# A change to a kernel

A Trainium2 kernel in raw Bass. Each change is traced through the code before it is run; then its result is given, and at the end why.

## The inputs

From the reference program:

~~~python
D_MODEL = 2048
BATCH = 1
SEQ = 256
DEPTH = 1
CHUNK = 64
D_MIX = D_MODEL
D_LRU = D_MIX // 2
N_LRU_HEADS = 8
LRU_HEAD_DIM = D_LRU // N_LRU_HEADS
D_SC = D_MIX - D_LRU
N_SC_GROUPS = 16
SC_GROUP_DIM = D_SC // N_SC_GROUPS
LRU_CONV_W = 4
SC_CONV_W = 3
RG_C = 8.0
D_FF = 5632
EPS = 1e-6
D_IN = 2 * D_LRU + 3 * D_SC
kernel_name = "hybrid_rglru_shortconv_macaron_block"
_drawn_inputs = setup_inputs
def setup_inputs(seed: int = 0) -> dict:
    key = jax.random.key(seed)
    ks = jax.random.split(key, 32)
    f32 = jnp.float32
    def nrm(k, shape, fan_in):
        return jax.random.normal(k, shape, f32) * (fan_in ** -0.5)
    def gain(k, shape):
        return 1.0 + 0.05 * jax.random.normal(k, shape, f32)
    L = DEPTH
    u = jax.random.uniform(ks[20], (L, D_LRU), f32, 0.9, 0.999)
    a0 = u ** (1.0 / RG_C)
    lam = jnp.log(a0) - jnp.log1p(-a0)
    return {
        "x": jax.random.normal(ks[0], (BATCH, SEQ, D_MODEL), f32),
        "ffn1_pre_g": gain(ks[1], (L, D_MODEL)),
        "ffn1_w_gate": nrm(ks[2], (L, D_MODEL, D_FF), D_MODEL),
        "ffn1_w_up": nrm(ks[3], (L, D_MODEL, D_FF), D_MODEL),
        "ffn1_w_down": nrm(ks[4], (L, D_FF, D_MODEL), D_FF),
        "ffn1_post_g": gain(ks[5], (L, D_MODEL)),
        "mix_pre_g": gain(ks[6], (L, D_MODEL)),
        "w_in": nrm(ks[7], (L, D_MODEL, D_IN), D_MODEL),
        "lru_conv_w": nrm(ks[8], (L, LRU_CONV_W, D_LRU), LRU_CONV_W),
        "lru_conv_b": 0.01 * jax.random.normal(ks[9], (L, D_LRU), f32),
        "lru_w_r": nrm(ks[10], (L, N_LRU_HEADS, LRU_HEAD_DIM, LRU_HEAD_DIM), LRU_HEAD_DIM),
        "lru_b_r": 0.01 * jax.random.normal(ks[11], (L, N_LRU_HEADS, LRU_HEAD_DIM), f32),
        "lru_w_i": nrm(ks[12], (L, N_LRU_HEADS, LRU_HEAD_DIM, LRU_HEAD_DIM), LRU_HEAD_DIM),
        "lru_b_i": 0.01 * jax.random.normal(ks[13], (L, N_LRU_HEADS, LRU_HEAD_DIM), f32),
        "lru_lambda": lam,
        "sc_conv_w": nrm(ks[14], (L, SC_CONV_W, D_SC), SC_CONV_W),
        "w_out": nrm(ks[15], (L, D_MIX, D_MODEL), D_MIX),
        "mix_post_g": gain(ks[16], (L, D_MODEL)),
        "ffn2_pre_g": gain(ks[17], (L, D_MODEL)),
        "ffn2_w_gate": nrm(ks[18], (L, D_MODEL, D_FF), D_MODEL),
        "ffn2_w_up": nrm(ks[19], (L, D_MODEL, D_FF), D_MODEL),
        "ffn2_w_down": nrm(ks[21], (L, D_FF, D_MODEL), D_FF),
        "ffn2_post_g": gain(ks[22], (L, D_MODEL)),
    }
def setup_inputs(seed=0):
    import zlib
    import numpy as np
    out = dict(_drawn_inputs(seed))
    spreads = {}
    factors = {'lru_conv_b': 3.309, 'lru_b_r': 64.0, 'lru_b_i': 52.549, 'ffn2_post_g': 3.577}
    for name, (base, spread) in spreads.items():
        noise = np.random.default_rng([zlib.crc32(name.encode()), seed]).standard_normal(out[name].shape)
        drawn = base * np.exp(spread * noise) if base else spread * noise
        out[name] = __import__('jax').numpy.asarray(drawn.astype(out[name].dtype))
    for name, factor in factors.items():
        out[name] = (out[name] * factor).astype(out[name].dtype)
    return out
~~~

## The kernel

This version passes the check below. Parts that the changes do not touch are left out, as marked.

~~~python
import concourse.bass as bass
from concourse import mybir
from contextlib import ExitStack
import math
P = 128
TOK = 2
W = 512
GK = 2
SLOTS = 4
EPS = 1e-6
def hybrid_block_kernel(nc, x, f1_pre, f1_wg, f1_wu, f1_wd, f1_post, mix_pre, w_in, conv_w, conv_b,
                        w_r, b_r, w_i, b_i, lam, sc_w, w_out, mix_post, f2_pre, f2_wg, f2_wu, f2_wd,
# ... lines 13 to 21 left out
    T = TOK * P
    KD, KF = D // P, F // P
# ... lines 24 to 27 left out
    GP, GF = KD // GK, KF // GK
# ... lines 29 to 37 left out
    before, uses, last_use, count = [], [], [None] * SLOTS, [0] * SLOTS
# ... lines 39 to 108 left out
    with ctx:
        def sb(name, shape, dt=f32):
            return ctx.enter_context(nc.sbuf_tensor(name, shape, dt))
        def sem(name):
            return ctx.enter_context(nc.semaphore(name))
        ring_at = (nc.sbuf_base + 31) // 32 * 32
        raw = sb("raw", [P, SLOTS, GK, W])
        w_hi = sb("w_hi", [P, SLOTS, GK, W], f32r)
        w_lo = sb("w_lo", [P, SLOTS, GK, W], f32r)
# ... lines 118 to 149 left out
        hT_hi, hT_lo, o = hT_all[:, 0], hT_all[:, 1], o // 2
        hT32, _ = at("hT32", [P, KF, T], o)
        xf, o = at("xf", [P, n_forms, 2, P], 0, f32r)
        xf32, _ = at("xf32", [P, n_forms, 2, P], 0)
        x32, _ = at("x32", [P, KD, T], o)
        tsum, _ = at("tsum", [P, 2, 3, W], o)
# ... lines 156 to 160 left out
        ring = 4 * SLOTS * GK * W
# ... lines 162 to 175 left out
        d_raw = [over(f"d_raw{n}", [P, 4, W], f32, a) for n, (a, _) in enumerate(d_places)]
        d_lo = [over(f"d_lo{n}", [P, 4, W], f32r, a) for n, (a, _) in enumerate(d_places)]
        d_hi = [over(f"d_hi{n}", [P, 4, W], f32r, a) for n, (_, a) in enumerate(d_places)]
# ... lines 179 to 188 left out
        def ds_before(g):
            return DS[DS.index(g) - 1]
        def kept(c):
            return (hid, hid_x)[c]
        def unit(ring_of, p):
            return ring_of[p % 4 // 2][:, p % 2]
        def half(q):
            return (act_g, act_x) if q[1] % 2 == 0 else (hid, hid_x)
        def product(q, b):
            return half(q)[b // 2][:, b % 2]
        o = 4 * KD * T
        pad = TAPS_A - 1
        xc, o = at("xc", [P, MC, T], o)
        rr, o = at("rr", [P, MC, T], o)
        ii, o = at("ii", [P, MC, T], o)
        gl0, o = at("gl0", [P, MC, T], o)
        gl1, o = at("gl1", [P, MC, T], o)
        xpad, o = at("xpad", [P, MC, pad + T], o)
        assert o <= 4 * KF * T
        o = 4 * KF * T + 4 * KD * T
        aa, o = at("aa", [P, MC, T], o)
        bb, o = at("bb", [P, MC, T], o)
        cc, o = at("cc", [P, MC, T], o)
        yc, o = at("yc", [P, MC, T], o)
        yy, o = at("yy", [P, MC, T], o)
        w_ri, o = at("w_ri", [P, 2, HEADS, P], o)
        gl = (gl0, gl1)
        ps = ctx.enter_context(nc.psum_tensor("ps", [P, 8 * W], f32))
        XP, HD = 4, 6
        def bank(n, width=W, start=0):
            if isinstance(n, int):
                return ps[:, n * W + start:n * W + start + width]
            return ps[:, ds(n * W + start, width)]
        def columns(n, width=W):
            return slice(n * width, n * width + width) if isinstance(n, int) else ds(n * width, width)
        def part(t):
            return slice(t * P, t * P + P)
        raw_full = [sem(f"raw_full{s}") for s in range(SLOTS)]
        hi_ready = sem("hi_ready")
        lo_ready = sem("lo_ready")
        w_used = sem("w_used")
        tok0_done = sem("tok0_done")
        x_in = [sem(f"x_in{k}") for k in range(TOK * NC)]
        table_in = sem("table_in")
        small_a_in, small_b_in = sem("small_a_in"), sem("small_b_in")
        heads_in, gpost_in = sem("heads_in"), sem("gpost_in")
        pool_set = sem("pool_set")
        pads_set = sem("pads_set")
        small_xp = sem("small_xp")
        cst_ready = sem("cst_ready")
        sq_done = sem("sq_done")
        fg_done = sem("fg_done")
        tot_post = sem("tot_post")
        eps_set = sem("eps_set")
        rstd_post = sem("rstd_post")
        resid_new = sem("resid_new")
        blk_xp = sem("blk_xp")
        blk_hi = sem("blk_hi")
        blk_lo = sem("blk_lo")
        blk_sq = sem("blk_sq")
        tot_pre, mean_pre = sem("tot_pre"), sem("mean_pre")
        rstd_pre = sem("rstd_pre")
        silu_done = sem("silu_done")
        hid_done = sem("hid_done")
        hid_xp = sem("hid_xp")
        hT_hi_done = sem("hT_hi_done")
        hT_lo_done = sem("hT_lo_done")
        z_out = sem("z_out")
        z_xp = sem("z_xp")
        z_taken = sem("z_taken")
        step = sem("step")
        lam_neg = sem("lam_neg")
        lam_sig = sem("lam_sig")
        xc_ready = sem("xc_ready")
        head_mm = sem("head_mm")
        head_sig = sem("head_sig")
        tanh_done = sem("tanh_done")
        a_done = sem("a_done")
        sqrt_done = sem("sqrt_done")
        y_ready = sem("y_ready")
# ... lines 269 to 274 stand in the diff
        pair_used = sem("pair_used")
        unit_hi, unit_lo = sem("unit_hi"), sem("unit_lo")
        unit_used = sem("unit_used")
        sums_done = sem("sums_done")
        t_hi_done, t_lo_done = sem("t_hi_done"), sem("t_lo_done")
        bank_done = sem("bank_done")
        m1_out = sem("m1_out")
        evac = sem("evac")
        act_ready = sem("act_ready")
        pair_hid = sem("pair_hid")
        hT_out = sem("hT_out")
        x32_done = sem("x32_done")
        form_sum, form_hi, form_lo = sem("form_sum"), sem("form_hi"), sem("form_lo")
        resid_kept, resid_back = sem("resid_kept"), sem("resid_back")
        d_full = [sem(f"d_full{n}") for n in range(4)]
        d_hi_done, d_lo_done, d_used = sem("d_hi_done"), sem("d_lo_done"), sem("d_used")
        d_sums = sem("d_sums")
        d_b12 = [sem(f"d_b12_{n}") for n in range(2)]
        d_pair = [sem(f"d_pair{n}") for n in range(2)]
        d_u1 = sem("d_u1")
        dsum_hi_done, dsum_lo_done = sem("dsum_hi_done"), sem("dsum_lo_done")
        d_form, d_form_hi, d_form_lo = sem("d_form"), sem("d_form_hi"), sem("d_form_lo")
        n1_done, n1_out = sem("n1_done"), sem("n1_out")
        n6_done, n7_done = sem("n6_done"), sem("n7_done")
        rest_ready = sem("rest_ready")
        rest_added = sem("rest_added")
        kept_out = sem("kept_out")
        pair_done = sem("pair_done")
        def seven(q, p):
            return p in SEVEN[q[1]]
        def d_loaded(f, p):
            loads = [32 if g in DS else 16 for g in range(p % 4, NU, 4)]
            return f * sum(loads) + sum(loads[:p // 4 + 1])
        def pair_sem(f, g):
            return (ds_count(f, g) - 1) % 2
        def d_pair_sum(f, g):
            n = (ND - NF_D) * f + DS.index(g)
            return d_pair[n % 2], 16 * (n // 2 + 1)
        def u1_by_dve(f, g):
            return g >= GF and g in DS
        def u1_count(f, g):
            return NF_D * f + DS.index(g) - (ND - NF_D) + 1
        def d_pairs(f, g):
            return 16 * ((ds_count(f, g) - 1) // 2 + 1)
        def d_count(f, p):
            return NU * f + p + 1
        def ds_count(f, p):
            return ND * f + DS.index(p) + 1
        def unit_count(f, q, p):
            return lin(q, GP, UNITS * f + p + 1)
        def turns(q, a, b):
            it, c = q
            return b if isinstance(it, int) else it * a + b
        def seven_place(q, p):
            return first_seven[q[1]] + SEVEN[q[1]].index(p)
        def seven_count(f, q, p):
            return turns(q, turn_sevens, NS * f + seven_place(q, p) + 1)
        def sums_count(f, q, p, back=0):
            return turns(q, 2 * turn_sevens, 2 * (NS * f + seven_place(q, p) + 1) - back)
        def seven_sem(q, p):
            return seven_place(q, p) % 2
        def pair_count(f, q, p):
            units = [p in SEVEN[c] for c in range(HALVES)]
            return turns(q, 16 * sum(units[1:1 + TURN]), 16 * (sum(units) * f + sum(units[:q[1] + 1])))
        def raw_loads(c, p):
            return [32 if r in SEVEN[c] else 16 for r in range(p % 4, p + 1, 4)]
        def raw_count(f, q, p):
            halves = [sum(raw_loads(c, p % 4 + 4)) for c in range(HALVES)]
            return turns(q, sum(halves[1:1 + TURN]),
                         sum(halves) * f + sum(halves[:q[1]]) + sum(raw_loads(q[1], p)))
        def two_back(f, q, p):
            n = seven_place(q, p) - 2
            c = max(c for c in range(HALVES) if first_seven[c] <= n)
            return unit_count(f, (q[0], c), SEVEN[c][n - first_seven[c]])
        BLOCKS = [(0, 0), (0, 1), (1, 0), (1, 1), (0, 2), (0, 3), (1, 2), (1, 3)]
        NBLK = len(BLOCKS)
        CONV_W, CONV_B, B_R, B_I, LAM, SC_W = (
            3 * KD + HEADS * n for n in (0, TAPS_A, TAPS_A + 1, TAPS_A + 2, TAPS_A + 3, TAPS_A + 4))
        HI_FIRST = ("split:0 hi:0 split:1 hi:1 split:2 split:3 hi:2 hi:3 split:4 hi:4 split:5 hi:5 "
                    "split:6 split:7 hi:6 hi:7")
# ... lines 355 to 376 left out
        def _(sync):
# ... lines 378 to 395 left out
            def load_chunk(pl, w, c, js):
                for j in js:
                    load(pl, j, w[:, GK * j:GK * j + GK, columns(c)])
            def ffn(f):
# ... lines 400 to 418 left out
                for g in range(NU):
# ... lines 420 to 426 left out
                    k, b = GK * KK[g], d_raw[d_place(g)]
# ... lines 428 to 433 left out
                    else:
                        sync.dma_start(b.rearrange("p (k n) c -> p k (n c)", k=GK),
                                       w_down[:, k:k + GK, first:first + 2 * W]).then_inc(d_full[g % 4], 16)
                pl = Place(down)
                for j in range(2 * SLOTS):
                    if j < SLOTS:
                        if j % 2 == 0:
                            sync.wait_ge(d_used, d_count(f, NU - 4 + j // 2))
                        sync.dma_start(raw[:, pl.slot(j)], w_down[:, GK * j:GK * j + GK, columns(2)]
                                       ).then_inc(raw_full[pl.slot(j)], 16)
                    else:
                        load(pl, j, w_down[:, GK * (j - SLOTS):GK * (j - SLOTS) + GK, columns(3)])
# ... lines 446 to 450 left out
            def load_half(f, w, q):
                it, c = q
                for p in range(GP):
# ... lines 454 to 466 left out
                    if seven(q, p):
# ... lines 468 to 472 left out
                        sync.dma_start(raw_u[:, B12], w[:, GK * p + 1, cols(1, 1)]).then_inc(pair_raw[p], 16)
                    if q[1] or p >= 4:
                        sync.wait_ge(unit_used, unit_count(f, q, p - 4))
                    if seven(q, p):
                        sync.dma_start(raw_u[:, B21:B22 + 1].rearrange("p n c -> p (n c)"),
                                       w[:, GK * p, cols(0, 2)]).then_inc(unit_raw[p % 4], 16)
                        sync.dma_start(raw_u[:, B11], w[:, GK * p + 1, cols(0, 1)]).then_inc(unit_raw[p % 4], 16)
                    else:
                        sync.dma_start(raw_u.rearrange("p (k n) c -> p k (n c)", k=GK),
                                       w[:, GK * p:GK * p + GK, cols(0, 2)]).then_inc(unit_raw[p % 4], 16)
# ... lines 483 to 505 left out
        def _(pool):
# ... lines 507 to 528 left out
            def forms(f):
                for k, (t, c) in enumerate(BLOCKS):
                    pool.wait_ge(blk_lo, NBLK * 2 * f + k + 1)
                    tiles = slice(MC * c, MC * c + MC)
                    pool.tensor_tensor(x32[:, tiles, part(t)], xT_hi[:, tiles, part(t)].bitcast(f32),
                                       xT_lo[:, tiles, part(t)].bitcast(f32), ALU.add).then_inc(x32_done, 1)
# ... lines 535 to 537 left out
                def tile(p, k, t):
                    return x32[:, 2 * p + k:KD:4, part(t)]
                base = NF * f
                pool.tensor_tensor(form("D1", 0), tile(0, 1, 0), tile(0, 1, 1), ALU.subtract).then_inc(form_sum, 1)
                pool.tensor_tensor(xf32[:, FORM[0, "D2"], 1], x32[:, 0, part(0)], x32[:, 0, part(1)], ALU.subtract
# ... lines 543 to 554 left out
                pool.tensor_tensor(one("S1"), x32[:, 7, part(1)], x32[:, 6, part(1)], ALU.add).then_inc(form_sum, 1)
                pool.wait_ge(form_sum, base + 8)
                pool.tensor_tensor(one("S2"), one("S1"), x32[:, 7, part(0)], ALU.subtract).then_inc(form_sum, 1)
                pool.wait_ge(form_sum, base + 9)
                pool.tensor_tensor(one("S4"), x32[:, 6, part(0)], one("S2"), ALU.subtract).then_inc(form_sum, 1)
            def pair_sum(f, q, p):
                first = W + 2 * W * (q // 2)
                pool.wait_ge(pair_raw[p], pair_count(f, (0, q), p))
                pool.dma_start(unit(u_raw, p)[:, B12], ffn_w[f][q % 2][:, GK * p + 1, first:first + W],
# ... lines 564 to 569 left out
            def down_pairs(f):
                for g in DS:
# ... lines 572 to 575 left out
                    pool.dma_start(d_raw[d_place(g)][:, B12], ffn_w[f][2][:, GK * KK[g] + 1, first:first + W],
# ... lines 577 to 592 left out
        def _(act):
# ... lines 594 to 616 left out
            def block_hi(r, k):
                t, c = BLOCKS[k]
                act.wait_ge(blk_xp, NBLK * r + k + 1)
                for m in range(MC):
                    f = MC * c + m
                    ins = sc.activation(xT_hi[:, f, part(t)], bank(2 * c + t, P, m * P), ACT.Copy,
# ... lines 623 to 643 left out
            def hidden_copy(f, r, src, first, t):
                act.wait_ge(hid_xp, r)
                tiles = slice(first, first + MC) if isinstance(first, int) else ds(first, MC)
                sc.copy(hT32[:, tiles, part(t)], bank(src).rearrange("p (m q) -> p m q", q=P)).then_inc(hT_out, 1)
# ... lines 648 to 742 left out
            def hidden_hi(f, b):
# ... lines 744 to 746 left out
                sc.copy(hT_hi[:, tiles], hT32[:, tiles]).then_inc(hT_hi_done, 1)
# ... lines 748 to 919 left out
        def _(dve):
# ... lines 921 to 951 left out
            def block_lo(r, k):
                t, c = BLOCKS[k]
                dve.wait_ge(blk_hi, NBLK * r + k + 1)
                for m in range(MC):
                    f = MC * c + m
                    ins = ve.scalar_tensor_tensor(out=xT_lo[:, f, part(t)], in0=bank(2 * c + t, P, m * P),
                                                  scalar=cst[:, r * KD + f:r * KD + f + 1],
                                                  in1=xT_hi[:, f, part(t)].bitcast(f32),
# ... lines 960 to 994 left out
            def hidden_lo(f, b):
# ... lines 996 to 999 left out
                ve.tensor_tensor(hT_lo[:, tiles], hT32[:, tiles], hT_hi[:, tiles].bitcast(f32), ALU.subtract
# ... lines 1001 to 1184 left out
            def down_form(f, n, late=False):
                units = D_FORMS[late]
                def tile(k, t):
                    first = GK * (SLOTS + 2 * units.start) + k
                    return hT32[:, first:first + 2 * GK * (units.stop - units.start - 1) + 1:2 * GK, part(t)]
# ... lines 1190 to 1295 left out
                    src = xpad[:, m, first_col + k:first_col + k + T]
                    wk = cst[:, weights + HEADS * k:weights + HEADS * k + 1]
                    if k == 0 and bias is not None:
                        ins = ve.tensor_scalar(dst[:, m], src, wk, bias, ALU.mult, ALU.add)
                    elif k == 0:
                        ins = ve.tensor_scalar(dst[:, m], src, wk, None, ALU.mult)
                    else:
                        ins = ve.scalar_tensor_tensor(out=dst[:, m], in0=src, scalar=wk, in1=dst[:, m],
                                                      op0=ALU.mult, op1=ALU.add)
                    if k == taps - 1 and done is not None:
                        ins.then_inc(done, 1)
                    else:
                        chain(ins)
            def lru_conv(jc, m):
                hd = jc * MC + m
                dve.wait_ge(z_taken, 2 * Z.index(("lru", jc)) + 2)
                if jc:
                    dve.wait_ge(head_mm, MC * jc)
                conv(xc, m, 0, TAPS_A, CONV_W + hd, cst[:, CONV_B + hd:CONV_B + hd + 1], xc_ready)
            def lru(jc, what):
                if what == "ix":
                    dve.wait_ge(head_sig, jc * MC + MC)
                    chain(ve.tensor_tensor(ii[:], ii[:], xc[:], ALU.mult))
                elif what == "b":
                    dve.wait_ge(sqrt_done, jc + 1)
                    chain(ve.scalar_tensor_tensor(out=bb[:], in0=aa[:], scalar=1.0, in1=bb[:],
                                                  op0=ALU.add, op1=ALU.mult))
                    chain(ve.tensor_tensor(bb[:], bb[:], ii[:], ALU.mult))
                elif what[0] == "s":
                    for m in (int(what[1]), int(what[1]) + 1):
                        chain(ve.tensor_tensor_scan(out=yc[:, m], data0=aa[:, m], data1=bb[:, m], initial=0.0,
                                                    op0=ALU.mult, op1=ALU.add))
                else:
                    if jc:
                        dve.wait_ge(y_lo, jc)
                    ve.tensor_tensor(yy[:], yc[:], gl[jc][:], ALU.mult).then_inc(y_ready, 1)
            def z_take(q):
                kind, jc = Z[q]
                if kind not in ("x", "b"):
                    return
                dve.wait_ge(z_xp, q + 1)
                if kind == "x":
                    dve.wait_ge(z_taken, 2 * q)
                elif kind == "b":
                    dve.wait_ge(y_lo, 2 + jc)
                for h in range(2):
                    src = bank(XP + h).rearrange("p (m q) -> p m q", q=T)
                    dst = slice(2 * h, 2 * h + 2)
                    if kind == "x":
                        ve.tensor_tensor(xpad[:, dst, pad:], src, cc[:, dst], ALU.mult).then_inc(z_taken, 1)
                    else:
                        ve.tensor_tensor(yy[:, dst], src, yc[:, dst], ALU.mult).then_inc(z_taken, 1)
                if kind == "b":
                    dve.wait_ge(z_taken, 2 * q + 2)
                    dve.sem_inc(y_ready, 1)
            def short_conv(jc, m):
                ft = jc * MC + m
                dve.wait_ge(z_taken, 2 * Z.index(("x", jc)) + 2)
                dve.wait_ge(y_ready, 2 + jc)
                conv(yc, m, pad + 1 - TAPS_B, TAPS_B, SC_W + ft, None)
            LRU_CONV = {(Z.index(("lru", jc)) + 2, 1 + m): (jc, m) for jc in range(JC) for m in range(MC)}
            LRU = {(5, 0): (0, "ix"),
                   (5, 7): (0, "b"), (6, 0): (0, "s0"), (6, 1): (0, "s2"), (6, 2): (0, "y"),
                   (7, 0): (1, "ix"),
                   (7, 3): (1, "b"), (7, 4): (1, "s0"), (7, 5): (1, "s2"), (7, 6): (1, "y")}
            SHORT = {(7, 7): ((0, 0),), (8, 0): ((0, 1),), (8, 1): ((0, 2),), (8, 2): ((0, 3),),
                     (NZ, 0): ((1, 0),), (NZ, 1): ((1, 1),), (NZ, 2): ((1, 2),), (NZ, 3): ((1, 3),)}
            def mixer_steps(q, j):
                if (q, j) == (1, 4):
                    pre_norm(1)
                if (q, j) in Z_TAKE:
                    z_take(Z_TAKE[q, j])
                if (q, j) in LRU:
                    lru(*LRU[q, j])
                if (q, j) in LRU_CONV:
                    lru_conv(*LRU_CONV[q, j])
                for jc, m in SHORT.get((q, j), ()):
                    short_conv(jc, m)
                if (q, j) in Y_PART:
                    n = Y_PART[q, j]
# ... lines 1376 to 1381 stand in the diff
            ffn(0)
            hand_over(1)
            for q in range(1, NZ):
                for j in range(GP):
                    mixer_steps(q, j)
                    split(Place(starts["in"] + GP * q), j)
            for j in range(GP):
                mixer_steps(NZ, j)
                split(Place(starts["out"]), j)
            summed_chunks(1, starts["out"], GP, 5)
            ffn(1)
            for t in range(TOK):
                add_rest(1, t, NC - 1)
                post_norm(2, t)
                gain_bank(2, NC - 1, t)
                for c in range(NC):
                    update(2, NC * t + c, t, c)
        @block.tensor
        def _(pe):
            te = nc.tensor
            def products(pl, j, hi, lo, kt, t, dst, start, stop):
                s = pl.slot(j)
                for k in range(GK):
                    xh, xl = hi[:, kt + k, part(t)], lo[:, kt + k, part(t)]
                    te.matmul(dst, xh, w_hi[:, s, k], start=start and k == 0, stop=False)
                    te.matmul(dst, xh, w_lo[:, s, k], start=False, stop=False)
                    last = te.matmul(dst, xl, w_hi[:, s, k], start=False, stop=stop and k == GK - 1)
                return last
            def group(pl, j, hi, lo, jk, n_groups, banks):
                pe.wait_ge(lo_ready, pl.count(j))
                for t in range(TOK):
                    last = products(pl, j, hi, lo, GK * jk, t, banks[t], jk == 0, jk == n_groups - 1)
                last.then_inc(w_used, 1)
            def last_groups(pl, j0, hi, lo, n_groups, banks, at_group=None, r=None):
                for t in range(TOK):
                    for j in range(j0, n_groups):
                        if r and t == 1 and j == j0 + 2:
                            block_transpose(r, 0)
                        if t == 0:
                            if at_group:
                                at_group(j)
                            pe.wait_ge(lo_ready, pl.count(j))
                        last = products(pl, j, hi, lo, GK * j, t, banks[t], j == 0, j == n_groups - 1)
                        if t == TOK - 1:
# ... lines 1426 to 1431 stand in the diff
                    pe.wait_ge(resid_new, NBLK * (r - 1) + k + 1)
                else:
                    pe.wait_ge(x_in[k], 16)
                for m in range(MC):
                    last = te.transpose(bank(2 * c + t, P, m * P), resid[:, t, c * W + m * P:c * W + m * P + P],
                                        ident[:])
                last.then_inc(blk_xp, 1)
            def first_chunk(r):
                pl = Place(starts[PHASE[r]])
                def mm(k, h):
                    t, c = BLOCKS[k]
                    j = 2 * c + h
                    pe.wait_ge(lo_ready, pl.count(j))
                    pe.wait_ge(blk_lo, NBLK * r + k + 1)
                    last = products(pl, j, xT_hi, xT_lo, GK * j, t, bank(t), j == 0, j == GP - 1)
# ... lines 1447 to 1454 stand in the diff
                mm(1, 0)
                block_transpose(r, 3)
                mm(1, 1)
                for k in range(2, NBLK):
                    mm(k, 0)
                    if k + 2 < NBLK:
                        block_transpose(r, k + 2)
                    mm(k, 1)
            def summed_chunks(g0, n_groups, r):
                def chunk(pl, n, r=None):
                    banks = (bank(n * 2), bank(n * 2 + 1))
                    for j in range(n_groups - 4):
                        group(pl, j, hT_hi, hT_lo, j, n_groups, banks)
                    last_groups(pl, n_groups - 4, hT_hi, hT_lo, n_groups, banks, r=r)
                with pe.Fori(0, NC - 2) as it:
                    chunk(Place(g0 + n_groups, it, n_groups), it + 1)
                chunk(Place(g0 + (NC - 1) * n_groups), NC - 1, r)
            def hidden_transpose(f, t):
                pe.wait_ge(hid_done, TOK * (f + 1))
                if t:
                    pe.wait_ge(hT_out, ROUNDS * f + t)
                for m in range(MC):
                    last = te.transpose(bank(XB, P, m * P), hid[:, t, m * P:m * P + P], ident[:])
                last.then_inc(hid_xp, 1)
            def pair_transpose(f, q, n, dst):
                t, k = n // 2, n % 2
                pe.wait_ge(pair_hid, lin(q, 1, TOK * PAIRS * f + t - 1))
                if dst == XB:
                    pe.wait_ge(hT_out, lin(q, TOK, ROUNDS * f + n - TOK))
                for m in range(MC):
                    last = te.transpose(bank(dst, P, m * P), half((0, 1))[t][:, k, m * P:m * P + P], ident[:])
                last.then_inc(hid_xp, 1)
            def three(dst, xs, hi, lo, start, stop):
                te.matmul(dst, xs[0], hi, start=start, stop=False)
                te.matmul(dst, xs[0], lo, start=False, stop=False)
                return te.matmul(dst, xs[1], hi, start=False, stop=stop)
            def half_unit(f, q, p):
                c = q[1]
                a12, a22, a11, a21 = ((xT_hi[:, 2 * p + k, part(t)], xT_lo[:, 2 * p + k, part(t)])
                                      for k in range(2) for t in range(2))
                def form(name):
                    n = FORM[p, name]
                    return xf[:, n, 0], xf[:, n, 1]
                def raw_of(b):
                    return unit(u_hi, p)[:, b], unit(u_lo, p)[:, b]
                def plain(m, x1, b1, x2, b2):
                    three(bank(m), x1, *raw_of(b1), c == 0 and p == 0, False)
                    return three(bank(m), x2, *raw_of(b2), False, p == GP - 1)
                pe.wait_ge(unit_lo, unit_count(f, q, p))
                if c == 0 and p < 3:
                    pe.wait_ge(form_lo, NF * f + (2, 4, 7)[p])
                elif c == 1 and p == 3:
                    pe.wait_ge(form_lo, NF * (f + 1))
                if not seven(q, p):
                    end = p == GP - 1
                    last = plain(M3, form("D1"), B12, form("D2"), B22)
                    if end:
                        last.then_inc(bank_done, 1)
                    last = plain(M2, a11, B11, a12, B21)
                    if end:
                        last.then_inc(bank_done, 1)
                    last = plain(M5, a21, B12, a22, B22)
                    if end:
                        last.then_inc(bank_done, 1)
                    last = plain(M4, a21, B11, a22, B21)
                    last.then_inc(unit_used, 1)
                    return
                first, end = p == SEVEN[c][0], p == SEVEN[c][-1]
                emptied = first and c > 0
                done = EVAC * (HALVES * f - 1)
                u = seven_sem(q, p)
                def sum_of(b):
                    return t_hi[u][:, b], t_lo[:, u, b]
                def m1():
                    if emptied:
                        pe.wait_ge(m1_out, lin(q, 1, HALVES * f))
                    last = three(bank(M1), a11, *raw_of(B11), first, end)
                    if end:
                        last.then_inc(bank_done, 1)
                def m5():
# ... lines 1535 to 1571 left out
            def ffn(f):
                up, down = starts[f"up{f + 1}"], starts[f"down{f + 1}"]
                first_chunk(2 * f)
                if f == 0:
                    pe.wait_ge(small_b_in, 16 * 8)
                    te.transpose(bank(7, NB), small_b[:], ident[0:NB, 0:NB]).then_inc(small_xp, 1)
# ... lines 1578 to 1601 left out
            def down_unit(f, g):
                k0, first, last_of_pair = GK * KK[g], g in (0, GF), g == GF - 1
                a12, a22, a11, a21 = ((hT_hi[:, k0 + k, part(t)], hT_lo[:, k0 + k, part(t)])
                                      for k in range(GK) for t in range(TOK))
                b21, b22, b11, b12 = ((d_hi[d_place(g)][:, b], d_lo[d_place(g)][:, b]) for b in (B21, B22, B11, B12))
                def plain(n, x1, b1, x2, b2):
                    three(d_bank(g, n), x1, *b1, first, False)
                    last = three(d_bank(g, n), x2, *b2, False, last_of_pair)
                    if last_of_pair:
                        last.then_inc(pair_done, 1)
                    return last
                pe.wait_ge(d_lo_done, d_count(f, g))
                if g not in DS:
                    plain(N2, a11, b11, a12, b21)
                    plain(N4, a21, b11, a22, b21)
                    plain(N3, a11, b12, a12, b22)
                    three(d_bank(g, N8), a21, *b12, first, False)
                    last = three(d_bank(g, N8), a22, *b22, False, last_of_pair)
                    last.then_inc(d_used, 1)
                    return
                first, end = g in (DS[0], GF + 3), g in (DS[ND - NF_D - 1], DS[-1])
                def form(n):
                    m = (KK[g] - SLOTS) // 2
                    return xg[:, m, n, 0], xg[:, m, n, 1]
                def sum_of(b):
                    return dsum_hi[:, b], dsum_lo[:, b]
                if g == DS[0]:
                    pe.wait_ge(hT_out, ROUNDS * (f + 1))
                    pe.wait_ge(d_form_lo, 8 * f + 4)
                elif g == DS[ND - NF_D - 1]:
                    pe.wait_ge(d_form_lo, 8 * f + 8)
                elif first:
                    pe.wait_ge(fg_done, TOK * NC * 2 * f + 2 * TOK)
                last = three(d_bank(g, N1), a11, *b11, first, end)
                if end and g > GF:
                    last.then_inc(n1_done, 1)
                three(d_bank(g, N2), a12, *b21, False, False)
                three(d_bank(g, N3), form(S4), *b22, False, False)
                three(d_bank(g, N5), form(S1), *b12, first, end)
                pe.wait_ge(dsum_lo_done, ds_count(f, g))
                last = three(d_bank(g, N6), form(S2), *sum_of(U2), first, end)
                if end:
                    last.then_inc(n6_done, 1)
                last = three(d_bank(g, N7), form(D1), *sum_of(V3), first, end)
                if end:
                    last.then_inc(n7_done, 1)
                three(d_bank(g, N4), a22, *sum_of(V4), False, False).then_inc(d_used, 1)
            def down_last(f, pl, r):
                for j in range(SLOTS):
                    pe.wait_ge(lo_ready, pl.count(j))
                    for t in range(TOK):
                        last = products(pl, j, hT_hi, hT_lo, GK * j, t, bank((N2, N4)[t]), False, j == SLOTS - 1)
                    last.then_inc(w_used, 1)
                for t in range(TOK):
                    for j in range(SLOTS, 2 * SLOTS):
                        if r and t == 1 and j == SLOTS + 3:
                            block_transpose(r, 0)
                        if t == 0:
                            pe.wait_ge(lo_ready, pl.count(j))
                        last = products(pl, j, hT_hi, hT_lo, GK * (j - SLOTS), t, bank((N3, N8)[t]), False,
                                        j == 2 * SLOTS - 1)
                        if t == TOK - 1:
                            last.then_inc(w_used, 1)
                    if t == 0:
                        last.then_inc(tok0_done, 1)
            def z_transpose(q):
                pe.wait_ge(z_out, TOK * (q + 1))
                if q:
                    pe.wait_ge(z_taken, 2 * q)
                for t in range(TOK):
                    for m in range(MC):
                        last = te.transpose(bank(XP + m // 2, P, (m % 2) * T + t * P),
                                            hid[:, t, m * P:m * P + P], ident[:])
                last.then_inc(z_xp, 1)
            def head_products(jc, ms):
                for m in ms:
                    hd = jc * MC + m
                    pe.wait_ge(xc_ready, hd + 1)
                    pe.wait_ge(heads_in, 32)
                    if hd >= 2:
                        pe.wait_ge(head_sig, hd - 1)
                    for n in range(2):
                        last = te.matmul(bank(HD + m % 2, T, n * T), w_ri[:, n, hd], xc[:, m],
                                         start=True, stop=True)
# ... lines 1686 to 1691 stand in the diff
            pe.wait_ge(cst_ready, 1)
            ffn(0)
            first_chunk(1)
            for q in range(1, NZ):
                pl = Place(starts["in"] + GP * q)
                if q > 1:
                    pe.wait_ge(z_out, TOK * (q - 1))
                for j in range(GP):
                    group(pl, j, xT_hi, xT_lo, j, GP, (bank(2 * (q % 2)), bank(2 * (q % 2) + 1)))
                    if j == (4 if q == 1 else 3):
                        z_transpose(q - 1)
                    if (q, j) in HEADS_AT:
                        head_products(*HEADS_AT[q, j])
            pl = Place(starts["out"])
            pe.wait_ge(z_out, TOK * (NZ - 1))
            for j in range(4):
                if j % 2 == 0:
                    pe.wait_ge(y_lo, j // 2 + 1)
                group(pl, j, hT_hi, hT_lo, j, GP, (bank(0), bank(1)))
                if j == 1:
                    z_transpose(NZ - 1)
            def y_part(j):
                if j % 2 == 0:
                    pe.wait_ge(y_lo, j // 2 + 1)
            last_groups(pl, 4, hT_hi, hT_lo, GP, (bank(0), bank(1)), y_part)
            pe.wait_ge(head_sig, HEADS)
            summed_chunks(starts["out"], GP, 2)
            ffn(1)
_INS = ["x", "ffn1_pre_g", "ffn1_w_gate", "ffn1_w_up", "ffn1_w_down", "ffn1_post_g", "mix_pre_g", "w_in",
        "lru_conv_w", "lru_conv_b", "lru_w_r", "lru_b_r", "lru_w_i", "lru_b_i", "lru_lambda", "sc_conv_w",
        "w_out", "mix_post_g", "ffn2_pre_g", "ffn2_w_gate", "ffn2_w_up", "ffn2_w_down", "ffn2_post_g"]
def kernel(**inputs):
    import numpy as _np
    import concourse.bacc as _bacc
    from concourse import mybir as _mybir
    from concourse.bass_utils import run_bass_kernel_spmd as _run
    nc = _bacc.Bacc("TRN2", target_bir_lowering=False, num_devices=1)
    arrays, args = {}, []
    for name in _INS:
        a = _np.ascontiguousarray(inputs[name])
        arrays[f"in_{name}"] = a
        args.append(nc.dram_tensor(f"in_{name}", a.shape, _mybir.dt.from_np(a.dtype), kind="ExternalInput").ap())
    shape = tuple(inputs["x"].shape)
    args.append(nc.dram_tensor("out_0", shape, _mybir.dt.float32, kind="ExternalOutput").ap())
    hybrid_block_kernel(nc, *args)
    r = _run(nc, [arrays], core_ids=[0])
    return r.results[0]["out_0"]
~~~

## The check

Each version is built for the chip and then run in the instruction-level simulator with its race detector on. The run must end, and the outputs must be finite and agree with the reference within bounds. A version can fail by a data race, a semaphore race, a deadlock, NaN or inf, wrong values, a read of memory that it has not written, or a refusal by the build. The simulator fills memory that was never written with NaN and refuses most reads of bytes that still belong to an earlier tile.

## Change 1, to the kernel above

~~~diff
--- before.py
+++ after.py
@@ -269,6 +269,7 @@
         y_hi = sem("y_hi")
         y_lo = sem("y_lo")
         stored = sem("stored")
+        idle_set = sem("idle_set")
         unit_raw = [sem(f"unit_raw{n}") for n in range(4)]
         pair_raw = {p: sem(f"pair_raw{p}") for p in SEVEN[1]}
         unit_sum = {p: sem(f"unit_sum{p}") for p in SEVEN[1]}
@@ -1376,6 +1377,7 @@
                     dve.wait_ge(y_hi, n + 1)
                     ve.tensor_tensor(hT_lo[:, MC * n:MC * n + MC, :], yy[:],
                                      hT_hi[:, MC * n:MC * n + MC, :].bitcast(f32), ALU.subtract).then_inc(y_lo, 1)
+            ve.memset(hT_lo[:, 0:GK, :].bitcast(f32), 0.0).then_inc(idle_set, 1)
             dve.wait_ge(small_xp, 1)
             ve.tensor_copy(cst[:, 0:KD], bank(6, KD)).then_inc(cst_ready, 1)
             dve.wait_ge(cst_ready, 1)
@@ -1426,6 +1428,10 @@
                             last.then_inc(w_used, 1)
                     if t == 0:
                         last.then_inc(tok0_done, 1)
+            def idle_products(n):
+                for _ in range(n):
+                    te.matmul(bank(7), hT_lo[:, 0, part(0)], hT_lo[:, 0:GK, :].rearrange("p k n -> p (k n)"),
+                              start=True, stop=True)
             def block_transpose(r, k):
                 t, c = BLOCKS[k]
                 if r:
@@ -1447,8 +1453,11 @@
                     if t == TOK - 1:
                         last.then_inc(w_used, 1)
                 if not r:
+                    idle_products(6)
                     block_transpose(r, 0)
                 block_transpose(r, 1)
+                if not r:
+                    idle_products(5)
                 mm(0, 0)
                 mm(0, 1)
                 block_transpose(r, 2)
@@ -1686,6 +1695,8 @@
                     last.then_inc(head_mm, 1)
             HEADS_AT = {(Z.index(("lru", jc)) + dq, j): (jc, ms) for jc in range(JC)
                         for dq, j, ms in ((2, 6, (0, 1)), (3, 1, (2, 3)))}
+            pe.wait_ge(idle_set, 1)
+            idle_products(5)
             pe.wait_ge(pool_set, 3)
             pe.wait_ge(small_a_in, 16)
             te.transpose(bank(6, KD), small_a[:], ident[0:KD, 0:KD]).then_inc(small_xp, 1)
~~~

### Trace

1. The hunks, in order.
- Hunk 1: adds the semaphore `idle_set`.
- Hunk 2: adds a VectorE `memset` of `hT_lo[:, 0:GK, :]` through an f32 view, incrementing `idle_set`, ahead of `dve.wait_ge(small_xp, 1)`.
- Hunk 3: defines `idle_products(n)`: n matmuls into `bank(7)`, both operands from `hT_lo` tiles 0 and 1, `start=True, stop=True`, no increment.
- Hunk 4: `first_chunk` with r = 0 issues 6 of them before `block_transpose(0, 0)` and 5 after `block_transpose(0, 1)`.
- Hunk 5: TensorE opens with `pe.wait_ge(idle_set, 1)` and 5 of them.

2. Shapes. GK = 2 and T = 256, so the moving operand is [128, 512] and fills `bank(7)`, 512 fp32, exactly one bank. The stationary operand is [128, 128]. `hT_lo = hT_all[:, 1]`, and `hT_lo[:, MC * n:MC * n + MC, :]` in the mixer shows tiles of T columns. The merge `"p k n -> p (k n)"` needs the tile step to equal T; that holds if the hi/lo index is outermost, as `hT_all[:, 1]` indicates. The allocation of `hT_all` is left out.

3. Semaphore. `idle_set` gets one increment and one wait for 1. The memset has no printed wait ahead of it, and VectorE's wait on `small_xp` comes after it, so TensorE's new first wait cannot form a cycle with the transpose that raises `small_xp`. One more semaphore: the printed list comes to roughly 100 to 120 against 256 per core, which leaves room unless much is reserved.

4. First read of the zeroed bytes. All 16 idle matmuls (5 + 6 + 5) follow `pe.wait_ge(idle_set, 1)` in TensorE's stream, and the increment is attached to the memset itself. The reads are ordered after the write, and the products are zero, hence finite.

5. Operand type. `hT_lo` feeds `products` as `xl`, beside `w_hi`, which is f32r, and `hT_hi` is read by VectorE through `.bitcast(f32)`, so both are f32r. Is an f32r matmul operand allowed when its writer used an f32 view? Every printed writer of such a tensor (`block_hi`, `block_lo`, `hidden_hi`, `hidden_lo`, the `y_lo` subtraction) writes it under its f32r type; the new memset is the only printed one that does not. The Trainium skill does not say whether the build refuses this, so the point stays open as a risk, and zero is the same bit pattern under either view.

6. Does another tensor share those bytes early? The `at` layout puts `hT32` and `xf` at offsets inside the same region. `xc` begins at `4 * KD * T` and `aa` at `4 * KF * T + 4 * KD * T`; these match the ends of tiles 0..15 of `hT_hi` and of `hT_lo`, so `hT_lo` starts at `4 * KF * T` = 45056 bytes and tiles 0 and 1 span 45056 to 47104. `xf` starts at 0, and `x32` and `tsum` start where `xf` ends. `x32` is 16384 bytes. For it to reach 45056, `xf` would need more than 28672 bytes, that is more than 28 forms of 1024 bytes. `n_forms` is left out; the `form_lo` waits (2, 4, 7, then NF) and `form_sum` near base + 10 suggest a modest count. `hT32` with `o // 2` is not fully printed.

7. Later writers of `hT_lo` tiles 0 and 1. `forms` on the Pool engine waits on `blk_lo` k + 1, which follows `blk_hi` and `blk_xp`. For k = 0 and 1 this orders it after the first 11 idle matmuls, since the PSUM page of the Trainium skill states that matmuls start and complete in program order, but not after the last 5. That matters only if `x32` overlaps, which step 6 makes unlikely. `hidden_lo` follows `hid_xp` through `hT_out`, far later in TensorE's stream than the last idle matmul.

8. Bank 7. The next printed write is `te.transpose(bank(7, NB), small_b[:], ...)` after `first_chunk(0)`, on the same engine, so it lands after the idle results. Its readers wait on `small_xp`. Do the block transposes use bank 7 meanwhile? They write `bank(2 * c + t)`: block 0 gives bank 0, block 1 gives bank 2, and bank 7 belongs to block 7 (t = 1, c = 3), issued in the loop at k = 5, after all idle matmuls. `cst[:, 0:KD]` is copied from bank 6, a different bank. `start=True` clears bits only in bank 7, where no group is open at that time. A reader of bank 7 in the left-out pre-norm code would already need a TensorE write that is not printed before this point.

9. Weighing. No printed line gives a race, a deadlock or a changed value: the idle results are overwritten before any read. The riskiest new access is the matmul read of `hT_lo` tiles 0 and 1, closed by `pe.wait_ge(idle_set, 1)`. Left open are the f32 writer of an f32r operand and an unseen overlap of those bytes. The forecast is a pass.

Verdict before the run: it passes the check (chance of passing: 66 in 100).

### Result

The version passed the check. It also gave the right result on a Trainium2 chip.

## Why change 1 passed

A near version read memory that it had not written, or went out of bounds:

~~~text
RuntimeError: Attempt to read data for sbuf tensor hT_all_49 (id: 29) accessed memory that's potentially conflicting with
  - hT32_50 (line 148, 
~~~

From that version to this one:

~~~diff
--- before.py
+++ after.py
@@ -1378,5 +1378,5 @@
                     ve.tensor_tensor(hT_lo[:, MC * n:MC * n + MC, :], yy[:],
                                      hT_hi[:, MC * n:MC * n + MC, :].bitcast(f32), ALU.subtract).then_inc(y_lo, 1)
-            ve.memset(hT32[:, 0:GK, :], 0.0).then_inc(idle_set, 1)
+            ve.memset(hT_lo[:, 0:GK, :].bitcast(f32), 0.0).then_inc(idle_set, 1)
             dve.wait_ge(small_xp, 1)
             ve.tensor_copy(cst[:, 0:KD], bank(6, KD)).then_inc(cst_ready, 1)
~~~

The idle matmuls read `hT_lo[:, 0, part(0)]` and `hT_lo[:, 0:GK, :]` at the very start, before any real writer of those tiles has run. The line that keeps this right is `ve.memset(hT_lo[:, 0:GK, :].bitcast(f32), 0.0).then_inc(idle_set, 1)`. It writes exactly the bytes read, through a view of `hT_all`, the tensor the matmuls read. `pe.wait_ge(idle_set, 1)` stands ahead of all 16 idle matmuls.

The near version zeroed `hT32[:, 0:GK, :]` instead. Its message reports a read of `hT_all_49` conflicting with `hT32_50`: a read under one tensor's name of bytes held under another. The message does not name the instruction; it is likely the first idle matmul, the earliest printed read of `hT_lo`. `hT32` is placed with `o // 2` directly after `hT_lo` is defined, so it likely overlies `hT_lo`, which the conflict supports.

The rule comes from the message: the simulator refuses most reads under one tensor of bytes that still belong to another. In the passing kernel, `hidden_lo` writes `hT_lo[:, tiles]` from `hT32[:, tiles]`, under the `hT_all` name, before `products` reads it.

Bank 7 stays right because the idle results precede its next printed writes, block 7's transposes inside `first_chunk(0)` and then the `small_b` transpose; the PSUM page of the Trainium skill states that matmuls start and complete in program order. The near version on a chip: not run.

The trace in hindsight. The forecast was right. Step 4 decided it, though it tested order only and never asked under which tensor name the bytes were written, which is what the near version broke. One sentence of step 8 is false: the next printed write to bank 7 is not the `small_b` transpose but block 7's transposes, issued inside `first_chunk(0)`, which the same step goes on to place after all idle matmuls, so its conclusion stands. The counts hold: 16 matmuls, 11 before block 1's transpose completes, bytes 45056 to 47104, block 7 issued at k = 5. Step 6 passed over `hT32` as "not fully printed", the one overlay that mattered, and rested on the left-out `n_forms`. Steps 2, 3 and 8 leaned on left-out lines or an estimate. The result settles the doubts of steps 2, 3, 5 and 7: the build accepted the merge, the extra semaphore and the f32-view writer, and no race was reported.

To carry over. When dummy matmuls read SBUF that several named tensors overlay, check that the initialising write goes through the same tensor the matmuls read, covers the same tiles, and is covered by the increment the first read waits on.
